# Transformer layer with bidirectional state-space heads, attention and squared-ReLU MLP

A Trainium2 kernel in raw Bass, and a series of changes to it. Each change is traced through the code, then its result is given.

One program per engine queue runs the layer for 256 tokens, ordered against each other by semaphores. The sync engine streams weight chunks into eight `raw[j]` buffers; the scalar engine rounds each into `w_hi[j]`, the vector engine forms the remainder `w_lo[j]`, and both run `LEAD` chunks ahead of the tensor engine. Windows of 24 slots interleave these products with the state-space groups, whose phase is `k = s - o` with `o` from `GROUP_SLOT`, and later with the attention heads. For each group the scalar engine copies projections out of PSUM into one half of `conv_in`, a five-tap convolution accumulates in `conv`, and Tanh and `silu` produce `xbc`. Counts on `xbc_in`, `conv_step`, `conv_tanh` and `xbc_ready` order that chain.

## The inputs

The reference program's inputs, by name, type and shape:

~~~text
x: float32 [1, 256, 2048]
norm_mix_g: float32 [1, 2048]
w_in: float32 [1, 2048, 12352]
q_norm_g: float32 [1, 128]
k_norm_g: float32 [1, 128]
rel_bias: float32 [32, 16]
conv_w: float32 [1, 5, 4096]
conv_b: float32 [1, 4096]
dt_bias: float32 [1, 2, 32]
a_log: float32 [1, 2, 32]
d_skip: float32 [1, 32]
ssd_norm_g: float32 [1, 2048]
w_out: float32 [1, 4096, 2048]
norm_mlp_g: float32 [1, 2048]
w_up: float32 [1, 2048, 8192]
w_down: float32 [1, 8192, 2048]
~~~

## The kernel

This version passes the check below. Parts that the changes do not touch are left out, as marked.

~~~python
import math
from contextlib import ExitStack
import numpy as np
import concourse.bass as bass
from concourse import mybir
P = 128
SEQ, D_MODEL = 256, 2048
HEADS, HEAD_DIM = 16, 128
SSM_HEADS, GROUPS = 32, 8
PER_GROUP = SSM_HEADS // GROUPS
BUCKETS = 32
EPS = 1e-6
PATTERNS = ((128, 1), (512, 4), (2048, 16))
TT = SEQ // P
UNIT = 512
KT = 16
CH = 8
KC = KT // CH
X_SPLIT = 1280
WIN = 3 * CH
LEAD = 4
COL_Q, COL_K, COL_V, COL_Z, COL_X = 0, 2048, 4096, 6144, 8192
COL_B, COL_C, COL_DT = 10240, 11264, 12288
GROUP_SLOT = (-4, 8, 20)
DECAY_SLOTS = {6: 0, 7: 1, 8: 2, 11: 3}
CONV_SLOTS = {3: ((1, 0, 2),), 4: ((1, 2, 4),), 5: ((2, 0, 2),), 6: ((2, 2, 4), (3, 0, 2)), 7: ((3, 2, 4), (4, 0, 2)),
              9: ((4, 2, 4),)}
DT_STEPS = 21
ROW = 384
def t5_bucket(rel):
    nb = BUCKETS // 2
    max_exact = nb // 2
    n = np.abs(rel)
    nf = np.maximum(n, 1).astype(np.float32)
    large = max_exact + (np.log(nf / np.float32(max_exact)) / np.float32(math.log(1024 / max_exact))
                         * np.float32(nb - max_exact)).astype(np.int32)
    return (rel > 0) * nb + np.where(n < max_exact, n, np.minimum(large, nb - 1))
# ... lines 38 to 44 left out
def build(nc, x, norm_mix_g, w_in, q_norm_g, k_norm_g, rel_bias, conv_w, conv_b, dt_bias, a_log,
          d_skip, ssd_norm_g, w_out, norm_mlp_g, w_up, w_down, bias_table, out):
    f32, f32r = mybir.dt.float32, mybir.dt.float32r
    ALU, ACT, AX = mybir.AluOpType, mybir.ActivationFunctionType, mybir.AxisListType
# ... lines 49 to 56 left out
    rel_rows = nc.dram_tensor("rel_rows", [HEADS, 512], f32).ap()
    rel_tiles = nc.dram_tensor("rel_tiles", [P, HEADS, ROW], f32).ap()
    decay_rows = nc.dram_tensor("decay_rows", [64, SEQ], f32).ap()
    with ctx:
        words = (nc.sbuf_usable_end - nc.sbuf_base - 64) // 32 * 8
        ctx.enter_context(nc.sbuf_tensor("arena", [P, words], f32))
# ... lines 63 to 109 left out
        def at_of(cursor, size):
            offset = cursor[0]
            cursor[0] += size
            return offset
# ... lines 114 to 167 left out
        psum = ctx.enter_context(nc.psum_tensor("psum", [P, 8, UNIT], f32))
        M0, M1 = psum[:, 6, :], psum[:, 7, :]
        def bank_pair(n):
            return psum[:, 2 * n:2 * n + 2, :]
        def tiles(n):
            return bank_pair(n).rearrange("p b (t s) -> p (b t) s", t=2)
        def sem(name):
            return ctx.enter_context(nc.semaphore(name))
# ... lines 176 to 178 left out
        table_in, ones_rounded, sq_high, sq_low = (sem(n) for n in ("table_in", "ones_rounded", "sq_high", "sq_low"))
        rows_in, relw_in, col_in, dtw_in, dskip_in = (sem(n) for n in (
            "rows_in", "relw_in", "col_in", "dtw_in", "dskip_in"))
        consts, pool_masks = sem("consts"), sem("pool_masks")
        x_sq, x_sq_dve, x_ms, x_rs, rs_diagonal, rs_spread, rs_row_in = (sem(n) for n in (
            "x_sq", "x_sq_dve", "x_ms", "x_rs", "rs_diagonal", "rs_spread", "rs_row_in"))
        params_t, params_ready, rel_done, rel_copied, rel_stored = (sem(n) for n in (
            "params_t", "params_ready", "rel_done", "rel_copied", "rel_stored"))
        xt_done, xg_ready, xh_ready, xl_ready = (sem(n) for n in ("xt_done", "xg_ready", "xh_ready", "xl_ready"))
        dt_hi_ready, dt_lo_ready, dt_done, dt_act, dt_step, dt_tok, decay_stored = (sem(n) for n in (
            "dt_hi_ready", "dt_lo_ready", "dt_done", "dt_act", "dt_step", "dt_tok", "decay_stored"))
        m0_free, m1_free = sem("m0_free"), sem("m1_free")
        xbc_in, conv_first, conv_step, conv_tanh, xbc_ready = (sem(n) for n in (
            "xbc_in", "conv_first", "conv_step", "conv_tanh", "xbc_ready"))
        decay_in = sem("decay_in")
        args_ready, decays_ready, mix_ready, y_done = (sem(n) for n in (
            "args_ready", "decays_ready", "mix_ready", "y_done"))
        x_transposed, xtok_ready, cb_done, cb_masked = (sem(n) for n in (
            "x_transposed", "xtok_ready", "cb_done", "cb_masked"))
        gated, gate_squared, norm_summed, ms_ready, root_ready, diag_ready, norm_spread, rn_ready = (sem(n) for n in (
            "gated", "gate_squared", "norm_summed", "ms_ready", "root_ready", "diag_ready", "norm_spread", "rn_ready"))
        normed, ssd_hi, ssd_lo = sem("normed"), sem("ssd_hi"), sem("ssd_lo")
        z_tanh, z_ready = sem("z_tanh"), sem("z_ready")
        qk_sq, qk_ss, qk_ms, qk_rs, qk_normed, v_high, v_low = (sem(n) for n in (
            "qk_sq", "qk_ss", "qk_ms", "qk_rs", "qk_normed", "v_high", "v_low"))
        bias_in = [sem(f"bias_in{i}") for i in range(2)]
# ... lines 205 to 212 left out
        block = ctx.enter_context(nc.Block())
        def positive(count):
            return not isinstance(count, int) or count > 0
        def wait_low(eng, U, j):
            eng.wait_ge(lo_dve, CH * U + j + 1)
        MIX_UNITS = 24
        OUT_U = MIX_UNITS
        MLP_U = OUT_U + 8
        @block.sync
        def _(sp):
            def load(U, j, pieces):
# ... lines 224 to 226 left out
                for src in pieces:
                    n = src.shape[-1]
                    sp.dma_start(raw[j][:, :, at:at + n], src).then_inc(raw_in[j], 16 * len_of[len(pieces)])
                    at += n
            len_of = {1: 3, 3: 1}
            def in_cols(j, c0, n=UNIT):
                return w_in_v[:, KC * j:KC * (j + 1), ds(c0, n)]
            def ssd_window(w, m):
                for s in range(WIN):
                    r, j = divmod(s, CH)
                    if r < 2:
                        g = 2 * w + r
                        load(3 * w + r, j, [in_cols(j, COL_X + 256 * g, 256), in_cols(j, COL_B + 128 * g, 128),
                                            in_cols(j, COL_C + 128 * g, 128)])
                        if m is None and s == 5:
                            sp.dma_start(dt_raw[:, :, :], w_in_v[:, :, COL_DT:COL_DT + 64]).then_inc(dtw_in, 16)
                            sp.dma_start(dtcol[:, 0:1], dt_bias[0].rearrange("d (h o) -> (d h) o", o=1)).then_inc(col_in, 16)
                            sp.dma_start(dtcol[:, 1:2], a_log[0].rearrange("d (h o) -> (d h) o", o=1)).then_inc(col_in, 16)
                            sp.dma_start(dskip_all[:, :], d_skip[0:1, :].broadcast_to([P, SSM_HEADS])).then_inc(dskip_in, 16)
                    else:
                        load(3 * w + r, j, [in_cols(j, COL_Z + UNIT * w)])
                    decay_loads(s, w, m)
            def load_decay(g):
                src = decay_rows.rearrange("(d h) s -> d h s", d=2)[:, ds(PER_GROUP * g, PER_GROUP), :]
                for d in range(2):
                    sp.dma_start(decay[:, d], src[d:d + 1].broadcast_to([P, PER_GROUP, SEQ])).then_inc(decay_in, 16)
            def decay_loads(s, w, m):
                if s == 2 and m is not None:
# ... lines 255 to 262 left out
            def load_bias(s, g):
                if s in (10, 14, 18, 22):
                    h = (s - 10) // 4
                    sp.wait_ge(logits, 4 * g + h + 1)
                    sp.dma_start(bias_t[h % 2][:, :].rearrange("p (o j) -> p o j", o=1),
                                 rel_tiles[:, ds(4 * g + h, 1), :]).then_inc(bias_in[h % 2], 16)
            def att_window(a, m, g):
                for s in range(WIN):
# ... lines 271 to 319 left out
        def _(pool):
            pool.memset(ident[:, :], 1.0).then_inc(consts, 1)
            pool.memset(ones[:, :], 1.0).then_inc(consts, 1)
            pool.memset(halfneg[:, :], -0.5).then_inc(consts, 1)
            pool.memset(relw[:, :], 1.0).then_inc(consts, 1)
            pool.memset(one_row[:, :], 1.0).then_inc(consts, 1)
            pool.memset(prefix[:, :, 0:1], 0.0).then_inc(consts, 1)
            pool.memset(conv_in[:, :, :, 0:2], 0.0).then_inc(consts, 1)
            pool.memset(conv_in[:, :, :, SEQ + 2:SEQ + 4], 0.0).then_inc(consts, 1)
            pool.memset(dtcol[:, 3:4], 1.0).then_inc(consts, 1)
            pool.memset(mask[:, :, :], 1.0).then_inc(consts, 1)
# ... lines 331 to 342 left out
            def qk_root(n):
                pool.wait_ge(qk_ms, n + 1)
                pool.tensor_tensor(qk_s[:, 2, :], qk_s[:, 1, :], halfneg[:, :], ALU.pow).then_inc(qk_rs, 1)
            def norm_root_of(G):
                pool.wait_ge(ms_ready, G + 1)
                pool.tensor_tensor(norm_root, norm_ms, halfneg[:, 0:2], ALU.pow).then_inc(root_ready, 1)
# ... lines 349 to 353 left out
                qk_root(n)
            with pool.Fori(1, 4) as a:
                qk_root(2 * a)
                qk_root(2 * a + 1)
        @block.scalar
        def _(act):
            act.dma_start(x_in[:, 1, :].rearrange("p (n c) -> p n c", c=UNIT), x_v[:, 1]).then_inc(x_in_s[1], 16)
            act.wait_ge(consts, 2)
            act.activation(squares_act[:, 0:1], ones[:, 0:1], ACT.Square).then_inc(table_in, 1)
            act.wait_ge(table_in, 1)
            act.activation(ones_r[:, :], ones[:, :], ACT.Copy).then_inc(ones_rounded, 1)
            act.dma_start(reltab[:, :], bias_table).then_inc(relw_in, 16)
            act.wait_ge(consts, 4)
            act.dma_start(relw[0:BUCKETS, :], rel_bias).then_inc(relw_in, 16)
            act.wait_ge(table_in, 1)
            act.wait_ge(x_in_s[0], 16)
            act.activation(squares_act[:, :], x_in[:, 0, :], ACT.Square, accum_out=small[:, 0:1]).then_inc(x_sq, 1)
            act.wait_ge(x_in_s[1], 16)
            act.wait_ge(x_sq, 1)
            act.activation(squares_act[:, X_SPLIT:], x_in[:, 1, X_SPLIT:], ACT.Square, accum_out=small[:, 44:45]).then_inc(x_sq, 1)
            def x_high(R):
                r = R % 8
                act.wait_ge(xg_ready, R + 1)
                act.activation(actT_hi[:, KC * r:KC * r + KC, :], xg[R % 2][:, :, :], ACT.Copy).then_inc(xh_ready, 1)
            def high(U, j):
                act.wait_ge(raw_in[j], 48 * (U + 1))
                act.activation(w_hi[j][:, :, :], raw[j][:, :, :], ACT.Copy).then_inc(hi_ready, 1)
            def high_ahead(U0, s):
                n, j = divmod(s + LEAD, CH)
                high(U0 + n, j)
            def xbc_copy(G, i, w):
                act.wait_ge(chunk_used, WIN * w + CH * (i + 1))
                if not isinstance(G, int) or G > 1:
                    act.wait_ge(conv_step, 16 * (G - 1))
                act.wait_ge(consts, 8)
                act.activation(conv_in[:, i, :, 2:2 + SEQ], tiles(i), ACT.Copy).then_inc(xbc_in, 1)
            def z_tanh_of(m):
                act.wait_ge(chunk_used, WIN * (m + 1))
                act.wait_ge(gated, 2 * m + 1)
                act.activation(zs[:, :, :], tiles(2), ACT.Tanh, scale=0.5).then_inc(z_tanh, 1)
            def decays(G, h):
                H, w = 4 * G + h, mix[h]
                act.wait_ge(decay_in, 32 * (G + 1))
                act.wait_ge(y_done, H + 1)
                f, b = ds(H, 1), ds(32 + H, 1)
                for k, (d, l, src, col) in enumerate(((1, 1, 1, b), (0, 1, 1, f), (1, 0, 0, b), (0, 0, 0, f))):
                    ins = act.activation(w[:, 1 + k, :], decay[:, d, h, P * l:P * l + P], ACT.Relu,
                                         bias=tokn[:, src, col], scale=-1.0)
                ins.then_inc(args_ready, 1)
                act.activation(w[:, 0, :], decay[:, 1, h, 0:P], ACT.Exp, bias=tokp[:, 2, b])
                act.activation(w[:, 5, :], decay[:, 0, h, P:2 * P], ACT.Exp, bias=tokp[:, 2, f])
                act.wait_ge(args_ready, H + 1)
                act.activation(w[:, 1:5, :], w[:, 1:5, :], ACT.Exp, scale=-1.0).then_inc(decays_ready, 1)
            def conv_first_of(G, i):
                act.wait_ge(xbc_in, G + 1)
                act.wait_ge(params_ready, 8)
                if positive(G):
                    act.wait_ge(xbc_ready, G)
                for c in range(4):
                    tile = 2 * G + c if c < 2 else (16 + G if c == 2 else 24 + G)
                    ins = act.activation(conv[:, c, :], conv_in[:, i, c, 0:SEQ], ACT.Identity,
                                         scale=parA[:, ds(tile, 1)], bias=parB[:, ds(32 + tile, 1)])
                ins.then_inc(conv_first, 1)
            def conv_tanh_of(G):
                act.wait_ge(conv_step, 16 * (G + 1))
                act.activation(conv_t[:, :, :], conv[:, :, :], ACT.Tanh).then_inc(conv_tanh, 1)
            def next_group(G, i, k):
                if k == 2:
                    conv_first_of(G, i)
                if k in DECAY_SLOTS:
                    decays(G, DECAY_SLOTS[k])
                if k == 10:
                    conv_tanh_of(G)
            def ssd_slot(s, m, more=True):
                for i, o in enumerate(GROUP_SLOT):
                    G, k = 2 * m + i, s - o
                    if not 0 <= k < 16 or (i == 2 and not more):
                        continue
                    if k == 9:
                        act.wait_ge(gated, G + 2)
                        act.activation(gate_sq[:, :, :], gate[:, :, :], ACT.Square).then_inc(gate_squared, 1)
                        act.wait_ge(gate_squared, G + 1)
                        act.activation(sq_hi[:, :, :], gate_sq[:, :, :], ACT.Copy).then_inc(sq_high, 1)
                    if k == 12:
                        act.wait_ge(norm_spread, G + 1)
                        act.activation(rnorm[:, :], M1[:, 0:SEQ], ACT.Copy).then_inc(m1_free, 1)
                    if k == 13:
                        act.wait_ge(normed, G + 1)
                        for c in range(2):
                            ins = act.activation(cat_hi[:, ds(KT + 2 * G + c, 1), :], gate_n[:, c:c + 1, :], ACT.Copy,
                                                 scale=parB[:, ds(96 + 2 * G + c, 1)])
                        ins.then_inc(ssd_hi, 1)
                    if i != 1 or more:
                        next_group(G + 1, 1 - i % 2, k)
            def qk_square(n, i, a):
                act.wait_ge(chunk_used, WIN * (4 + a) + CH * (i + 1))
                if positive(n):
                    act.wait_ge(qk_ss, n)
                act.activation(sq_tmp[:, :, :], bank_pair(i), ACT.Square).then_inc(qk_sq, 1)
            def v_copy(a):
                act.wait_ge(chunk_used, WIN * (5 + a))
                act.wait_ge(att_lo, 4 * a + 1)
                act.activation(v_hi[:, :, :], bank_pair(2), ACT.Copy).then_inc(v_high, 1)
            def att_slot(s, g):
                for h in range(4):
                    H = 4 * g + h
                    if s == h + 1:
                        act.wait_ge(qk_transposed, H + 1)
                        act.activation(qkT_hi[:, h, 0, :], (M0, M1)[h % 2][:, 0:SEQ], ACT.Copy, scale=gqk[:, 0:1])
                        act.activation(qkT_hi[:, h, 1, :], (M0, M1)[h % 2][:, SEQ:2 * SEQ], ACT.Copy)\
                            .then_inc(qkT_high, 1)
                    if s == 6 + 4 * h:
                        act.wait_ge(neg_max, H + 1)
                        for t in range(TT):
                            ins = act.activation(prob[h % 2][:, t, :], prob[h % 2][:, t, :], ACT.Exp,
                                                 bias=soft[:, h % 2, 1, t:t + 1], accum_out=soft[:, h % 2, 2, t:t + 1])
                        ins.then_inc(probs, 1)
                    if s == 8 + 4 * h:
                        act.wait_ge(p_transposed, H + 1)
                        act.activation(pT_hi[:, :, :], M1.rearrange("p (t s) -> p t s", t=2), ACT.Copy)\
                            .then_inc(pT_high, 1)
                    if s == 10 + 4 * h:
                        act.wait_ge(pv_done, H + 1)
                        act.activation(cat_hi[:, ds(H, 1), :], M1[:, 0:SEQ].rearrange("p (o s) -> p o s", o=1),
                                       ACT.Copy).then_inc(att_hi, 1)
            high(0, 0)
            act.wait_ge(rs_spread, 1)
            act.activation(rs_row[:, :], bank_pair(2)[:, 0, 0:SEQ], ACT.Copy).then_inc(rs_row_in, 1)
            high(0, 1)
            for R in range(8):
# ... lines 484 to 492 left out
            for s in range(CH - LEAD, WIN):
# ... lines 494 to 497 left out
                if s == 7:
                    act.wait_ge(dt_step, 2)
                    act.activation(dtv["e"][:, :], dtv["e"][:, :], ACT.Exp, scale=-1.0).then_inc(dt_act, 1)
                if s == 8:
                    act.wait_ge(rel_stored, 16)
# ... lines 503 to 506 left out
                    act.wait_ge(dt_step, 20)
                    act.dma_start(decay_rows[0:32, :].rearrange("h (c s) -> h c s", c=TT),
                                  prefix[0:32, :, 1:P + 1]).then_inc(decay_stored, 16)
                    act.dma_start(decay_rows[32:64, :].rearrange("h (c s) -> h c s", c=TT),
                                  prefix[32:64, :, 0:P]).then_inc(decay_stored, 16)
                if s == 9:
                    xbc_copy(0, 0, 0)
                if s == 17:
                    xbc_copy(1, 1, 0)
                if s == 10:
                    conv_first_of(0, 0)
                if s == 18:
                    conv_tanh_of(0)
                if s == 17:
                    act.wait_ge(m1_free, 1)
                if 17 <= s < 21:
                    decays(0, s - 17)
                next_group(1, 1, s - GROUP_SLOT[2])
            def ssd_window(w, m):
                for s in range(WIN):
                    high_ahead(3 * w, s)
                    if s == 0:
                        z_tanh_of(m)
                    ssd_slot(s, m)
                    if s == 9:
                        xbc_copy(2 * w, 0, w)
                    if s == 17:
                        xbc_copy(2 * w + 1, 1, w)
# ... lines 535 to 584 left out
            def hid_high(n, q):
                act.wait_ge(relu_squared, 4 * q + n + 1)
                act.activation(hid_hi[:, 4 * n:4 * n + 4, :], relu_sq[:, :, :], ACT.Copy).then_inc(hid_hi_s, 1)
# ... lines 588 to 599 left out
        def _(dve):
# ... lines 601 to 609 left out
            dve.wait_ge(x_sq, 2)
            tt_(small[:, 1:2], small[:, 1:2], small[:, 44:45], ALU.add).then_inc(x_sq_dve, 1)
            dve.wait_ge(x_sq_dve, 2)
            ts_(small[:, 2:4], small[:, 0:2], 1.0 / D_MODEL, EPS, ALU.mult, ALU.add).then_inc(x_ms, 1)
            dve.wait_ge(params_t, 1)
            dve.tensor_copy(parA[:, :], M0[:, 0:P]).then_inc(params_ready, 1)
            dve.tensor_copy(parB[:, :], M0[:, P:P + 114]).then_inc(params_ready, 1)
            dve.wait_ge(x_rs, 1)
            dve.wait_ge(pool_masks, 1)
            for t in range(TT):
                ts_(rs_diag[:, t, :], ident[:, :], small[:, 4 + t:5 + t], None, ALU.mult).then_inc(rs_diagonal, 1)
            def x_gain_root(R):
                dve.wait_ge(xt_done, R + 1)
# ... lines 623 to 646 left out
            def low(U, j):
                dve.wait_ge(hi_ready, CH * U + j + 1)
                tt_(w_lo[j][:, :, :], raw[j][:, :, :], w_hi[j][:, :, :].bitcast(f32), ALU.subtract).then_inc(lo_dve, 1)
            def low_ahead(U0, s):
                n, j = divmod(s + LEAD, CH)
                low(U0 + n, j)
            def scale_x(G):
                dve.wait_ge(x_transposed, G + 1)
                for n, (xdt, H) in enumerate(((xdt_f, 4 * G), (xdt_b, 32 + 4 * G))):
                    dt = tokp[:, 3:5, ds(H, PER_GROUP)].rearrange("p t (h o) -> p t h o", o=1)\
                        .broadcast_to([P, TT, PER_GROUP, 64])
                    ins = tt_(xdt[:, :, :].rearrange("p t (h e) -> p t h e", e=64),
                              M0.rearrange("p (t h e) -> p t h e", t=TT, e=64), dt, ALU.mult)
                ins.then_inc(xtok_ready, 1)
            def mix_head(G, h):
                H, w = 4 * G + h, mix[h]
                dve.wait_ge(decays_ready, H + 1)
                dve.wait_ge(cb_masked, G + 1)
                tt_(w[:, :, :], w[:, :, :], cbm[:, :, :], ALU.mult).then_inc(mix_ready, 1)
            def convolve(G, i, pieces):
                dve.wait_ge(conv_first, G + 1)
                for k, c0, c1 in pieces:
                    for c in range(c0, c1):
                        tile = 2 * G + c if c < 2 else (16 + G if c == 2 else 24 + G)
                        wt = parA[:, ds(32 * k + tile, 1)] if k < 4 else parB[:, ds(tile, 1)]
                        if k > 1:
                            dve.wait_ge(conv_step, 16 * G + 4 * (k - 2) + c + 1)
                        stt_(conv[:, c, :], conv_in[:, i, c, k:k + SEQ], wt, conv[:, c, :], ALU.mult, ALU.add)\
                            .then_inc(conv_step, 1)
            def silu(G):
                dve.wait_ge(conv_tanh, G + 1)
                stt_(xbc[:, :, :], conv_t[:, :, :], 1.0, conv[:, :, :], ALU.add, ALU.mult).then_inc(xbc_ready, 1)
            def mask_cb(G):
                dve.wait_ge(cb_done, G + 1)
                cb = M1.rearrange("p (t l) -> p t l", l=P)
                blocks = cbm[:, :, :].rearrange("p (a b) l -> p a b l", b=2)
                tt_(blocks[:, 0:3:2], cb.rearrange("p (a b) l -> p a b l", b=2),
                    mask[:, 0:4, :].rearrange("p (a b) l -> p a b l", b=2), ALU.mult)
# ... lines 685 to 694 left out
            def group_mean(G):
                dve.wait_ge(norm_summed, G + 1)
                ts_(norm_ms, M1[:, 0:2 * TT:2], 1.0 / (4 * 256), EPS, ALU.mult, ALU.add).then_inc(ms_ready, 1)
            def group_diag(G):
                dve.wait_ge(root_ready, G + 1)
                for t in range(TT):
                    ins = ts_(norm_diag[:, t, :], ident[:, :], norm_root[:, t:t + 1], None, ALU.mult)
                ins.then_inc(diag_ready, 1)
            def group_norm(G):
                dve.wait_ge(m1_free, G + 2)
                rb = rnorm[:, :].rearrange("p (o s) -> p o s", o=1).broadcast_to([P, 2, SEQ])
                tt_(gate_n[:, :, :], gate[:, :, :], rb, ALU.mult).then_inc(normed, 1)
            def group_low(G):
                dve.wait_ge(normed, G + 1)
                dve.wait_ge(ssd_hi, G + 1)
                for c in range(2):
                    k = ds(KT + 2 * G + c, 1)
                    ins = stt_(cat_lo[:, k, :], gate_n[:, c:c + 1, :], parB[:, ds(96 + 2 * G + c, 1)],
                               cat_hi[:, k, :].bitcast(f32), ALU.mult, ALU.subtract)
                ins.then_inc(ssd_lo, 1)
            def z_silu(m):
                dve.wait_ge(z_tanh, m + 1)
                stt_(zs[:, :, :], zs[:, :, :], 1.0, tiles(2), ALU.add, ALU.mult).then_inc(z_ready, 1)
            def next_group(G, i, k):
                if k in CONV_SLOTS:
                    convolve(G, i, CONV_SLOTS[k])
                if k == 11:
                    silu(G)
            def ssd_first(s, m):
                if s - GROUP_SLOT[0] == 11:
                    group_mean(2 * m)
                if s - GROUP_SLOT[1] == 11:
                    group_mean(2 * m + 1)
            def ssd_slot(s, m, more=True):
                for i, o in enumerate(GROUP_SLOT):
                    G, k = 2 * m + i, s - o
                    if not 0 <= k < 16 or (i == 2 and not more):
                        continue
                    if k == 1:
                        mask_cb(G)
                        scale_x(G)
                    if 2 <= k < 6:
                        mix_head(G, k - 2)
                    if k == 8:
                        gate_group(G, i, m)
                    if k == 9:
                        dve.wait_ge(sq_high, G + 1)
                        tt_(sq_lo[:, :, :], gate_sq[:, :, :], sq_hi[:, :, :].bitcast(f32), ALU.subtract)\
                            .then_inc(sq_low, 1)
                    if k == 11:
                        group_diag(G)
                    if k == 12:
                        group_norm(G)
                    if k == 14:
                        group_low(G)
                    if i != 1 or more:
                        next_group(G + 1, 1 - i % 2, k)
                if s == 1:
                    z_silu(m)
            def qk_sum(n):
                dve.wait_ge(qk_sq, n + 1)
                sq = sq_tmp[:, :, :].rearrange("p t (h e) -> p (t h) e", e=HEAD_DIM)
                dve.tensor_reduce(qk_s[:, 0, :], sq, axis=AX.X, op=ALU.add).then_inc(qk_ss, 1)
                dve.wait_ge(qk_ss, n + 1)
                ts_(qk_s[:, 1, :], qk_s[:, 0, :], 1.0 / HEAD_DIM, EPS, ALU.mult, ALU.add).then_inc(qk_ms, 1)
            def qk_norm(n, i, a):
                dve.wait_ge(qk_rs, n + 1)
# ... lines 762 to 764 left out
                tt_(qk_n[i][:, :, :].rearrange("p t (h e) -> p (t h) e", e=HEAD_DIM),
                    bank_pair(i).rearrange("p t (h e) -> p (t h) e", e=HEAD_DIM), rs, ALU.mult).then_inc(qk_normed, 1)
            def att_slot(s, g):
                if s == 2:
                    dve.wait_ge(v_high, g + 1)
                    tt_(v_lo[:, :, :], bank_pair(2), v_hi[:, :, :].bitcast(f32), ALU.subtract).then_inc(v_low, 1)
                for h in range(4):
                    H = 4 * g + h
                    i = h % 2
                    if s == h + 1:
                        dve.wait_ge(qkT_high, H + 1)
                        stt_(qkT_lo[:, h, 0, :], (M0, M1)[i][:, 0:SEQ], gqk[:, 0:1],
                             qkT_hi[:, h, 0, :].bitcast(f32), ALU.mult, ALU.subtract)
                        tt_(qkT_lo[:, h, 1, :], (M0, M1)[i][:, SEQ:2 * SEQ], qkT_hi[:, h, 1, :].bitcast(f32),
                            ALU.subtract).then_inc(qkT_ready, 1)
                    if s == 5 + 4 * h:
                        dve.wait_ge(scores, H + 1)
                        dve.wait_ge(bias_in[i], 16 * (2 * g + h // 2 + 1))
                        dve.memset(small[:, 40:41], 0.0)
                        for t in range(TT):
                            ins = dve.tensor_tensor_reduce(
                                out=prob[i][:, t, :], in0=M0[:, SEQ * t:SEQ * (t + 1)],
                                in1=bias_t[i][:, P * (1 - t):P * (1 - t) + SEQ], scale=1.0, scalar=-3e38,
                                op0=ALU.add, op1=ALU.max, accum_out=soft[:, i, 0, t:t + 1])
                        ins.then_inc(logits, 1)
                        dve.wait_ge(logits, H + 3)
                        ts_(soft[:, i, 1, :], soft[:, i, 0, :], -1.0, None, ALU.mult).then_inc(neg_max, 1)
                    if s == 6 + 4 * h:
                        dve.wait_ge(probs, H + 1)
                        dve.reciprocal(soft[:, i, 3, :], soft[:, i, 2, :]).then_inc(recip, 1)
                        dve.wait_ge(recip, H + 1)
                        for t in range(TT):
                            ins = ts_(prob[i][:, t, :], prob[i][:, t, :], soft[:, i, 3, t:t + 1], None, ALU.mult)
                        ins.then_inc(p_normed, 1)
                    if s == 8 + 4 * h:
                        dve.wait_ge(pT_high, H + 1)
                        tt_(pT_lo[:, :, :], M1.rearrange("p (t s) -> p t s", t=2), pT_hi[:, :, :].bitcast(f32),
                            ALU.subtract).then_inc(pT_ready, 1)
                    if s == 10 + 4 * h:
                        dve.wait_ge(att_hi, H + 1)
                        tt_(cat_lo[:, ds(H, 1), :], M1[:, 0:SEQ].rearrange("p (o s) -> p o s", o=1),
                            cat_hi[:, ds(H, 1), :].bitcast(f32), ALU.subtract).then_inc(att_lo, 1)
            dve.wait_ge(rs_row_in, 1)
            dve.wait_ge(params_ready, 2)
            for R in range(8):
                x_gain_root(R)
# ... lines 811 to 814 left out
            low(0, 7)
            dve.wait_ge(params_ready, 2)
            ts_(parA[:, :], parA[:, :], 0.5, None, ALU.mult).then_inc(params_ready, 1)
            ts_(parB[:, 0:64], parB[:, 0:64], 0.5, None, ALU.mult).then_inc(params_ready, 1)
            ts_(parB[:, 96:112], parB[:, 96:112], 0.5, None, ALU.mult).then_inc(params_ready, 1)
            ts_(gqk[:, :], parB[:, 112:113], parB[:, 113:114], 1.0 / math.sqrt(HEAD_DIM), ALU.mult, ALU.mult)\
                .then_inc(params_ready, 1)
            dve.wait_ge(dskip_in, 16)
            for i in range(2):
                dve.tensor_copy(dskip[64 * i:64 * i + 64, :], dskip_all[64 * i:64 * i + 64, i:SSM_HEADS:2])\
                    .then_inc(params_ready, 1)
            dve.wait_ge(rel_done, 1)
            dve.tensor_copy(relout[:, :], M1[0:HEADS, :]).then_inc(rel_copied, 1)
            dve.wait_ge(dt_hi_ready, 1)
            tt_(dt_lo[:, :, :], dt_raw[:, :, :], dt_hi[:, :, :].bitcast(f32), ALU.subtract).then_inc(dt_lo_ready, 1)
            dve.wait_ge(dt_act, 1)
            ts_(dtcol[:, 4:5], dtcol[:, 2:3], dtcol[:, 3:4], None, ALU.mult).then_inc(dt_step, 1)
            v, e, r, z, z2, p, soft_dt, a_dt = (dtv[n][:, :] for n in ("v", "e", "r", "z", "z2", "p", "soft", "a"))
            step = [1]
            def then_step(ins):
                ins.then_inc(dt_step, 1)
                step[0] += 1
                dve.wait_ge(dt_step, step[0])
            def dt_softplus(part):
# ... lines 839 to 848 left out
                dve.wait_ge(dt_done, 1)
                ts_(v, M0[0:64, 0:SEQ], dtcol[:, 0:1], None, ALU.add).then_inc(m0_free, 1)
                dve.wait_ge(m0_free, 1)
                then_step(stt_(e, v, -1.0, v, ALU.mult, ALU.max))
# ... lines 853 to 858 left out
            def dt_sums():
# ... lines 860 to 862 left out
                F, B = slice(0, 32), slice(32, 64)
# ... lines 864 to 869 left out
            def dt_tokens():
                dve.wait_ge(dt_tok, 1)
                ts_(tokn[:, :, :].rearrange("p a h -> p (a h)"), M1[:, 0:128], -1.0, None, ALU.mult)
                dve.tensor_copy(tokp[:, :, :].rearrange("p a h -> p (a h)"), M1[:, 0:320]).then_inc(m1_free, 1)
            for s in range(CH - LEAD, WIN):
                low_ahead(0, s)
# ... lines 876 to 879 left out
                if s == 14:
                    dt_tokens()
                next_group(0, 0, s - GROUP_SLOT[1])
                if s == 21:
                    dve.wait_ge(pool_masks, 4)
                    dve.wait_ge(m1_free, 1)
                    dve.wait_ge(params_ready, 8)
                    mask_cb(0)
                    scale_x(0)
                if s > 21:
                    mix_head(0, s - 22)
                next_group(1, 1, s - GROUP_SLOT[2])
            def ssd_window(w, m):
                for s in range(WIN):
                    ssd_first(s, m)
                    low_ahead(3 * w, s)
                    ssd_slot(s, m)
            def att_window(a, m, g):
                for s in range(WIN):
                    if m is not None:
                        ssd_first(s, m)
# ... lines 901 to 915 left out
            def out_add(n):
                dve.wait_ge(chunk_used, CH * (OUT_U + n + 1))
                dve.wait_ge(xres_in, 32)
                if n < 4:
                    tt_(xres[:, n], bank_pair((0, 1, 2, 0)[n]), xres[:, n], ALU.add).then_inc(added, 1)
                else:
                    tt_(acc[:, n - 4], bank_pair((1, 2, 0, 1)[n - 4]), xres[:, n - 4], ALU.add).then_inc(added, 1)
            def mid_block(b):
                for R in (8 + 2 * b, 9 + 2 * b):
# ... lines 925 to 939 left out
            dve.wait_ge(squared_mid, 8)
            dve.tensor_reduce(inv_ms[:, 0, :], ssum[:, :, :], axis=AX.X, op=ALU.add).then_inc(mid_step, 1)
            dve.wait_ge(mid_step, 1)
            ts_(inv_ms[:, 1, :], inv_ms[:, 0, :], 1.0 / D_MODEL, EPS, ALU.mult, ALU.add).then_inc(mid_step, 1)
            dve.wait_ge(mid_step, 2)
            dve.reciprocal(inv_ms[:, 2, :], inv_ms[:, 1, :]).then_inc(mid_step, 1)
# ... lines 946 to 953 left out
            def hid_low(n, q):
                dve.wait_ge(hid_hi_s, 4 * q + n + 1)
                tt_(hid_lo[:, 4 * n:4 * n + 4, :], relu_sq[:, :, :], hid_hi[:, 4 * n:4 * n + 4, :].bitcast(f32),
                    ALU.subtract).then_inc(hid_lo_s, 1)
            def down_add(U, n, q):
# ... lines 959 to 961 left out
                for t in range(TT):
                    stt_(acc[:, n, t, :], bank_pair(n)[:, t, :], inv_ms[:, 2, t:t + 1], acc[:, n, t, :],
                         ALU.mult, ALU.add).then_inc(down_added, 1)
            def mlp_quarter(q, start):
                for s in range(start, 8 * CH):
# ... lines 967 to 979 left out
        def _(pe):
            def mm(o, lhsT, rhs, first, last, **kw):
                return pe.matmul(o, lhsT, rhs, start=first, stop=last, **kw)
            pe.sem_inc(y_done, PER_GROUP)
# ... lines 984 to 1017 left out
            def group_products(G):
                pe.wait_ge(xbc_ready, G + 1)
                pe.wait_ge(m0_free, G + 1)
                for t in range(TT):
# ... lines 1022 to 1029 left out
            def ssd_slot(s, m, more=True):
                for i, o in enumerate(GROUP_SLOT):
                    G, k = 2 * m + i, s - o
                    if i == 2 and not more:
                        continue
                    if k == 0:
                        group_products(G)
                    if k in (5, 7):
                        pe.wait_ge(xtok_ready, G + 1)
                        pe.wait_ge(mix_ready, 4 * G + k - 3)
                        for h in (k - 5, k - 4):
                            rows, ch = slice(64 * (h % 2), 64 * (h % 2) + 64), slice(64 * h, 64 * h + 64)
                            c0 = SEQ * (h // 2)
                            both, second, first = slice(c0, c0 + SEQ), slice(c0 + P, c0 + SEQ), slice(c0, c0 + P)
                            mm(M0[rows, both], xdt_f[:, 0, ch], mix[h][:, 4:6, :], True, False)
                            mm(M0[rows, both], xdt_b[:, 1, ch], mix[h][:, 0:2, :], False, False)
                            mm(M0[rows, second], xdt_f[:, 1, ch], mix[h][:, 2, :], False, False)
                            mm(M0[rows, first], xdt_b[:, 0, ch], mix[h][:, 3, :], False, True).then_inc(y_done, 1)
                    if k == 10:
                        pe.wait_ge(sq_low, G + 1)
                        pe.wait_ge(ones_rounded, 1)
                        pe.wait_ge(cb_masked, G + 1)
                        for t in range(TT):
                            for n, (sq, c) in enumerate(((sq_lo, 0), (sq_lo, 1), (sq_hi, 0), (sq_hi, 1))):
                                ins = mm(M1[:, 2 * t:2 * t + 2], sq[:, c, P * t:P * t + P], ones_r[:, 0:2], n == 0, n == 3)
                        ins.then_inc(norm_summed, 1)
                    if k == 11:
                        pe.wait_ge(diag_ready, G + 1)
                        pe.wait_ge(ms_ready, G + 1)
                        for t in range(TT):
                            ins = mm(M1[:, P * t:P * (t + 1)], ones_r[:, :].bitcast(f32), norm_diag[:, t, :], True, True)
                        ins.then_inc(norm_spread, 1)
            def att_slot(s, g):
                for h in range(4):
                    H = 4 * g + h
                    if s == h:
                        pe.wait_ge(qk_normed, 2 * g + 2)
                        if h == 0:
                            pe.wait_ge(m0_free, 9)
                            pe.wait_ge(logits, 4 * g + 2)
# ... lines 1070 to 1111 left out
            pe.transpose(M0[:, P:P + 114], rowsB[:, :], ident[0:114, 0:114]).then_inc(params_t, 1)
            pe.wait_ge(params_ready, 2)
            for R in range(3):
                if R == 0:
                    pe.wait_ge(x_in_s[0], 16)
                    pe.wait_ge(x_in_s[1], 16)
                rows_round(R)
                if R == 0:
                    pe.wait_ge(ones_rounded, 1)
                    pe.wait_ge(rs_diagonal, 2)
                    for t in range(TT):
                        ins = mm(bank_pair(2)[:, 0, P * t:P * (t + 1)], ones_r[:, :].bitcast(f32), rs_diag[:, t, :], True, True)
                    ins.then_inc(rs_spread, 1)
            def dt_unit():
                pe.wait_ge(xg_ready, 8)
                pe.wait_ge(dt_lo_ready, 1)
                for k in range(KT):
                    for n, (w, a) in enumerate(((dt_hi, actT_lo), (dt_lo, actT_hi), (dt_hi, actT_hi))):
                        ins = mm(M0[0:64, 0:SEQ], w[:, k, :], a[:, k, :], k == 0 and n == 0, k == KT - 1 and n == 2)
                ins.then_inc(dt_done, 1)
            for s in range(WIN):
# ... lines 1133 to 1138 left out
                if s == 5:
                    pe.wait_ge(relw_in, 32)
                    pe.wait_ge(xg_ready, 8)
                    mm(M1[0:HEADS, :], relw[:, :], reltab[:, :], True, True).then_inc(rel_done, 1)
                if s == 6:
                    dt_unit()
# ... lines 1145 to 1152 left out
            def ssd_window(w, m):
                for s in range(WIN):
                    r, j = divmod(s, CH)
                    if j == 0:
                        if r < 2:
                            pe.wait_ge(xbc_in, 2 * (w - 1) + r + 1)
                        else:
                            pe.wait_ge(z_ready, w)
                    chunk_by_weights(3 * w + r, j, r)
                    ssd_slot(s, m)
            def att_window(a, m, g):
                for s in range(WIN):
                    r, j = divmod(s, CH)
                    if j == 0:
                        if m is not None:
                            pe.wait_ge((xbc_in, xbc_in, z_ready)[r], (7, 8, 4)[r])
                        elif r < 2:
                            pe.wait_ge(qk_normed, 2 * (a - 1) + r + 1)
# ... lines 1171 to 1233 left out
_INS = ["x", "norm_mix_g", "w_in", "q_norm_g", "k_norm_g", "rel_bias", "conv_w", "conv_b", "dt_bias", "a_log",
        "d_skip", "ssd_norm_g", "w_out", "norm_mlp_g", "w_up", "w_down"]
def kernel(**inputs):
# ... lines 1237 to 1240 left out
    for name in _INS:
        a = np.ascontiguousarray(inputs[name])
        arrays[f"in_{name}"] = a
        args.append(nc.dram_tensor(f"in_{name}", a.shape, mybir.dt.from_np(a.dtype), kind="ExternalInput").ap())
    table = bias_constants()
    arrays["bias_table"] = table
    args.append(nc.dram_tensor("bias_table", table.shape, mybir.dt.float32, kind="ExternalInput").ap())
    out = nc.dram_tensor("out", (1, SEQ, D_MODEL), mybir.dt.float32, kind="ExternalOutput").ap()
# ... lines 1249 to 1252 left out
~~~

## The check

Each version is built for the chip and then run in the instruction-level simulator with its race detector on. The run must end, and the outputs must be finite and agree with the reference within bounds. A version can fail by a data race (a PSUM bank conflict among them), a semaphore race, a deadlock, NaN or inf, wrong values, a read of memory that it has not written, or a refusal by the build. The simulator fills memory that was never written with NaN and refuses most reads of bytes that still belong to an earlier tile.

## Change 1, to the kernel above

This one passes the check and is taken as given; a later change starts from it.

~~~diff
--- before.py
+++ after.py
@@ -18,7 +18,7 @@
 KC = KT // CH
 X_SPLIT = 1280
 WIN = 3 * CH
-LEAD = 4
+LEAD = 5
 COL_Q, COL_K, COL_V, COL_Z, COL_X = 0, 2048, 4096, 6144, 8192
 COL_B, COL_C, COL_DT = 10240, 11264, 12288
 GROUP_SLOT = (-4, 8, 20)
@@ -664,8 +664,11 @@
                 dve.wait_ge(cb_masked, G + 1)
                 tt_(w[:, :, :], w[:, :, :], cbm[:, :, :], ALU.mult).then_inc(mix_ready, 1)
             def convolve(G, i, pieces):
-                dve.wait_ge(conv_first, G + 1)
+                dve.wait_ge(xbc_in, G + 1)
+                dve.wait_ge(params_ready, 8)
                 for k, c0, c1 in pieces:
+                    if k == 0 and positive(G):
+                        dve.wait_ge(xbc_ready, G)
                     for c in range(c0, c1):
                         tile = 2 * G + c if c < 2 else (16 + G if c == 2 else 24 + G)
                         wt = parA[:, ds(32 * k + tile, 1)] if k < 4 else parB[:, ds(tile, 1)]
~~~

## Change 2, on top of change 1

~~~diff
--- before.py
+++ after.py
@@ -18,13 +18,13 @@
 KC = KT // CH
 X_SPLIT = 1280
 WIN = 3 * CH
-LEAD = 5
+LEAD = 4
 COL_Q, COL_K, COL_V, COL_Z, COL_X = 0, 2048, 4096, 6144, 8192
 COL_B, COL_C, COL_DT = 10240, 11264, 12288
 GROUP_SLOT = (-4, 8, 20)
-DECAY_SLOTS = {6: 0, 7: 1, 8: 2, 11: 3}
-CONV_SLOTS = {3: ((1, 0, 2),), 4: ((1, 2, 4),), 5: ((2, 0, 2),), 6: ((2, 2, 4), (3, 0, 2)), 7: ((3, 2, 4), (4, 0, 2)),
-              9: ((4, 2, 4),)}
+DECAY_SLOTS = {6: 0, 7: 1, 8: 2, 10: 3}
+CONV_SLOTS = {3: ((0, 0, 4),), 4: ((1, 0, 2),), 5: ((1, 2, 4),), 6: ((2, 0, 4),), 7: ((3, 0, 4),), 9: ((4, 0, 2),),
+              10: ((4, 2, 4),)}
 DT_STEPS = 21
 ROW = 384
 def t5_bucket(rel):
@@ -404,25 +404,13 @@
                 act.activation(w[:, 5, :], decay[:, 0, h, P:2 * P], ACT.Exp, bias=tokp[:, 2, f])
                 act.wait_ge(args_ready, H + 1)
                 act.activation(w[:, 1:5, :], w[:, 1:5, :], ACT.Exp, scale=-1.0).then_inc(decays_ready, 1)
-            def conv_first_of(G, i):
-                act.wait_ge(xbc_in, G + 1)
-                act.wait_ge(params_ready, 8)
-                if positive(G):
-                    act.wait_ge(xbc_ready, G)
-                for c in range(4):
-                    tile = 2 * G + c if c < 2 else (16 + G if c == 2 else 24 + G)
-                    ins = act.activation(conv[:, c, :], conv_in[:, i, c, 0:SEQ], ACT.Identity,
-                                         scale=parA[:, ds(tile, 1)], bias=parB[:, ds(32 + tile, 1)])
-                ins.then_inc(conv_first, 1)
             def conv_tanh_of(G):
-                act.wait_ge(conv_step, 16 * (G + 1))
+                act.wait_ge(conv_step, 20 * (G + 1))
                 act.activation(conv_t[:, :, :], conv[:, :, :], ACT.Tanh).then_inc(conv_tanh, 1)
             def next_group(G, i, k):
-                if k == 2:
-                    conv_first_of(G, i)
                 if k in DECAY_SLOTS:
                     decays(G, DECAY_SLOTS[k])
-                if k == 10:
+                if k == 11:
                     conv_tanh_of(G)
             def ssd_slot(s, m, more=True):
                 for i, o in enumerate(GROUP_SLOT):
@@ -513,9 +501,7 @@
                     xbc_copy(0, 0, 0)
                 if s == 17:
                     xbc_copy(1, 1, 0)
-                if s == 10:
-                    conv_first_of(0, 0)
-                if s == 18:
+                if s == 19:
                     conv_tanh_of(0)
                 if s == 17:
                     act.wait_ge(m1_free, 1)
@@ -672,10 +658,13 @@
                     for c in range(c0, c1):
                         tile = 2 * G + c if c < 2 else (16 + G if c == 2 else 24 + G)
                         wt = parA[:, ds(32 * k + tile, 1)] if k < 4 else parB[:, ds(tile, 1)]
-                        if k > 1:
-                            dve.wait_ge(conv_step, 16 * G + 4 * (k - 2) + c + 1)
-                        stt_(conv[:, c, :], conv_in[:, i, c, k:k + SEQ], wt, conv[:, c, :], ALU.mult, ALU.add)\
-                            .then_inc(conv_step, 1)
+                        src = conv_in[:, i, c, k:k + SEQ]
+                        if k == 0:
+                            ts_(conv[:, c, :], src, wt, parB[:, ds(32 + tile, 1)], ALU.mult, ALU.add)\
+                                .then_inc(conv_step, 1)
+                        else:
+                            dve.wait_ge(conv_step, 20 * G + 4 * (k - 1) + c + 1)
+                            stt_(conv[:, c, :], src, wt, conv[:, c, :], ALU.mult, ALU.add).then_inc(conv_step, 1)
             def silu(G):
                 dve.wait_ge(conv_tanh, G + 1)
                 stt_(xbc[:, :, :], conv_t[:, :, :], 1.0, conv[:, :, :], ALU.add, ALU.mult).then_inc(xbc_ready, 1)
~~~

The change restores `LEAD` to 4, moves tap 0 of the convolution from `conv_first_of` on the scalar engine into `convolve`, and re-times the slots and `conv_step` counts. Two things are to be checked: whether `xbc_copy`, still waiting for `16 * (G - 1)`, overwrites `conv_in` only after group G-2 has read it, and whether each `convolve` wait on `conv_step` names the previous tap of its channel.

In `ssd_window(w, m)` the tensor engine's `pe.wait_ge(z_ready, w)` pairs with `z_silu(m)`, so m = w - 1. `xbc_copy(2 * w, 0, w)` at `s == 9` and `xbc_copy(2 * w + 1, 1, w)` at `s == 17` refill halves last read by groups 2w - 2 and 2w - 1. The wait `16 * (G - 1)` alone is too low: for G = 2 it is met after tap 3. But at s = 7 entry i = 0 has k = 11, and the scalar queue runs `conv_tanh_of` for group 2w - 1, whose `20 * (G + 1)` is 40w: every step of groups 0 to 2w - 1. Both copies stand behind that wait.

`CONV_SLOTS` posts 4 + 2 + 2 + 4 + 4 + 2 + 2 = 20 steps in tap order, so tap k of channel c posts count 20G + 4k + c + 1. The wait `20 * G + 4 * (k - 1) + c + 1` is tap k - 1 of that channel. Groups start 12 slots apart and use k from 3 to 10, so counts never mix. Tap 0 writes `conv` only after `xbc_ready` shows the previous `silu` done.

Verdict: it passes the check.

Result: the version passed the check.

## Change 3, on top of change 2

~~~diff
--- before.py
+++ after.py
@@ -188,8 +188,8 @@
         dt_hi_ready, dt_lo_ready, dt_done, dt_act, dt_step, dt_tok, decay_stored = (sem(n) for n in (
             "dt_hi_ready", "dt_lo_ready", "dt_done", "dt_act", "dt_step", "dt_tok", "decay_stored"))
         m0_free, m1_free = sem("m0_free"), sem("m1_free")
-        xbc_in, conv_first, conv_step, conv_tanh, xbc_ready = (sem(n) for n in (
-            "xbc_in", "conv_first", "conv_step", "conv_tanh", "xbc_ready"))
+        xbc_in, conv_step, conv_tanh, xbc_ready = (sem(n) for n in (
+            "xbc_in", "conv_step", "conv_tanh", "xbc_ready"))
         decay_in = sem("decay_in")
         args_ready, decays_ready, mix_ready, y_done = (sem(n) for n in (
             "args_ready", "decays_ready", "mix_ready", "y_done"))
@@ -384,7 +384,7 @@
             def xbc_copy(G, i, w):
                 act.wait_ge(chunk_used, WIN * w + CH * (i + 1))
                 if not isinstance(G, int) or G > 1:
-                    act.wait_ge(conv_step, 16 * (G - 1))
+                    act.wait_ge(conv_step, 20 * (G - 1))
                 act.wait_ge(consts, 8)
                 act.activation(conv_in[:, i, :, 2:2 + SEQ], tiles(i), ACT.Copy).then_inc(xbc_in, 1)
             def z_tanh_of(m):
~~~

The change deletes the `conv_first` semaphore and makes `xbc_copy` wait for 20 instead of 16 `conv_step` counts per group. Two things are to be checked: whether `20 * (G - 1)` counts exactly the steps that finish reading the `conv_in` half being overwritten and is reachable at that point, and whether no instruction still names `conv_first`.

In the version it starts from, `convolve` posts `conv_step` once per tap and channel: five taps by four channels, 20 per group. Tap 4 of channel 3 in group G - 2 posts count 20(G - 2) + 16 + 3 + 1 = 20(G - 1). That is the last read of half i, because groups G - 2 and G share it, so `20 * (G - 1)` names exactly that step. For reachability, window w copies G = 2w at s = 9 and G = 2w + 1 at s = 17, needing 40w - 20 and 40w. At s = 7, k = 11 of entry i = 0, the same queue has passed `conv_tanh_of` for group 2w - 1, whose `20 * (G + 1)` is 40w. Neither wait can block.

`conv_first` had its increment in `conv_first_of` and its wait in `convolve`. The former is gone together with its calls at `k == 2` and `s == 10`, and the latter waits on `xbc_in`, `params_ready`, `xbc_ready` and `conv_step`. The allocation unpacks four names from four strings, so the remaining semaphores keep their meaning.

Verdict: it passes the check.

Result: the version passed the check.

## Change 4, to the kernel above

~~~diff
--- before.py
+++ after.py
@@ -22,9 +22,9 @@
 COL_Q, COL_K, COL_V, COL_Z, COL_X = 0, 2048, 4096, 6144, 8192
 COL_B, COL_C, COL_DT = 10240, 11264, 12288
 GROUP_SLOT = (-4, 8, 20)
-DECAY_SLOTS = {6: 0, 7: 1, 8: 2, 11: 3}
-CONV_SLOTS = {3: ((1, 0, 2),), 4: ((1, 2, 4),), 5: ((2, 0, 2),), 6: ((2, 2, 4), (3, 0, 2)), 7: ((3, 2, 4), (4, 0, 2)),
-              9: ((4, 2, 4),)}
+DECAY_SLOTS = {6: 0, 7: 1, 8: 2, 10: 3}
+CONV_SLOTS = {3: ((0, 0, 4),), 4: ((1, 0, 2),), 5: ((1, 2, 4),), 6: ((2, 0, 4),), 7: ((3, 0, 4),), 9: ((4, 0, 2),),
+              10: ((4, 2, 4),)}
 DT_STEPS = 21
 ROW = 384
 def t5_bucket(rel):
~~~

The change replaces the `DECAY_SLOTS` and `CONV_SLOTS` tables, moving decay head 3 to slot 10, adding a tap-0 piece and re-timing the other taps. Two things are to be checked: whether `conv` receives tap 0 exactly once given that `conv_first_of` also applies it, and whether the `conv_step` waits, written for 16 counts per group, match the steps that `convolve` posts.

`conv_first_of` at `k == 2` writes each `conv[:, c, :]` on the scalar engine as tap 0 times `parA[:, ds(tile, 1)]` plus the bias. `convolve` is unchanged, so the new piece `(0, 0, 4)` at slot 3 runs `stt_` with `parA[:, ds(32 * k + tile, 1)]` at k = 0, the same weight, and adds tap 0 again. The sums are wrong.

The counts move too. A group now posts 20 steps while every wait assumes 16, so tap 2 of channel c in group 0 waits for c + 1, which tap 0 already posts. Tap 1 has no such wait at all: `if k > 1` skips it. At slot 4, tap 1 of channel 0 reads `conv[:, 0, :]`, which tap 0 wrote at slot 3 on the same engine. Its only wait in `convolve` is `conv_first`, posted before tap 0 ran. The Trainium skill's VectorE page says that same-engine order does not make a read after a write safe. This unordered read is a data race, met in group 0 before any doubled sum reaches an output.

Verdict: it fails with a data race.

Result: the version failed with a data race.

~~~text
RaceCondition: Single-core race (core 0)
READ(conv_125) without proper synchronization with prior op WRITE(conv_125) which is DVE instruction #86, but this READ is only synchronized with DVE instructions through #83.
Prior Instruction I-3753 : DVE TensorScalarPtr wait:S[conv_first]>=1 out=[dt.float32@conv_125_set:[[1024, 128], [1, 256]]] in=[dt.float32@conv_in_124_set:[[2080, 128], [1, 256]], dt.float32@parA_83_set:[[128, 128], [1, 1]], dt.float32@conv_125_set:[[1024, 128], [1, 256]]] op0=AluOpType.mult reverse0=False op1=AluOpType.add reverse1=False apply_transpose=False is_tensor_scalar_addr=False is_scalar_tensor_tensor=True is_tensor_tensor_scan=False negate_second_output=False  update:S[conv_step]++1
[cut]
~~~
